# A change to a kernel

A Trainium2 kernel in raw Bass. Each change is traced through the code before it is run; then its result is given, and at the end why.

## The inputs

From the reference program:

~~~python
D_MODEL = 1024
BATCH = 1
SEQ = 512
DEPTH = 2
GRID_W = 64
CTX_LEN = 256
N_MIXERS = 2
N_A_LAYERS = (DEPTH + 1) // 2
N_B_LAYERS = DEPTH // 2
CHUNK = 64
EPS = 1e-6
N_MOD = 6
A_HEADS = 8
A_DK = D_MODEL // 16
A_DV = D_MODEL // 8
A_PROJ = 2 * A_HEADS * A_DK + 2 * A_HEADS * A_DV + 4 * A_HEADS
CONV_W = 5
B_HEADS = 8
B_DK = D_MODEL // B_HEADS
B_DV = D_MODEL // B_HEADS
B_PROJ = 2 * B_HEADS * B_DK + 2 * B_HEADS * B_DV
ROPE_BASE = 10000.0
N_EXPERTS = 16
EXPERT_FF = D_MODEL
CAPACITY_FACTOR = 2
DEPTH_2 = 1
MIX_WIDTH = D_MODEL
DA_HEADS = 4
DA_QK_DIM = 64
DA_V_DIM = 2 * DA_QK_DIM
DA_WIDTH = DA_HEADS * DA_V_DIM
GLA_HEADS = 4
GLA_V_DIM = 64
GLA_K_DIM = GLA_V_DIM // 2
GLA_WIDTH = GLA_HEADS * GLA_V_DIM
GLA_GATE_RANK = 16
GLA_GATE_NORM = 16.0
GLA_CHUNK = 64
POOL_WINDOWS = (2, 4, 8, 16)
POOL_GROUPS = 4
POOL_WIDTH = MIX_WIDTH - DA_WIDTH - GLA_WIDTH
POOL_GROUP_DIM = POOL_WIDTH // POOL_GROUPS
DA_Q_COLS = DA_HEADS * 2 * DA_QK_DIM
DA_V_COLS = DA_WIDTH
def setup_inputs(seed=0):
    out = dict(first_inputs(seed))
    for name, value in second_inputs(seed + 1).items():
        if name != "x":
            out[name + "_2"] = value
    return out
def setup_inputs(seed=0):
    import zlib
    import numpy as np
    out = dict(_drawn_inputs(seed))
    spreads = {}
    factors = {'norm_mix_g': 4.553,
     'norm_ffn_g': 4.888,
     'mlstm_conv_b': 8.0,
     'mlstm_igate_b': 8.0,
     'mlstm_head_norm_g': 5.833,
     'ret_group_norm_g': 8.0,
     'lambda_vecs_2': 5.166,
     'gla_gate_b_2': 5.596}
    for name, (base, spread) in spreads.items():
        noise = np.random.default_rng([zlib.crc32(name.encode()), seed]).standard_normal(out[name].shape)
        drawn = base * np.exp(spread * noise) if base else spread * noise
        out[name] = jnp.asarray(drawn.astype(out[name].dtype))
    for name, factor in factors.items():
        out[name] = (out[name] * factor).astype(out[name].dtype)
    return out
~~~

## The kernel

This version passes the check below. Parts that the changes do not touch are left out, as marked.

~~~python
from contextlib import ExitStack
import numpy as np
import concourse.bass as bass
from concourse import mybir
F32 = mybir.dt.float32
U32 = mybir.dt.uint32
ACT = mybir.ActivationFunctionType
ALU = mybir.AluOpType
AX_X = mybir.AxisListType.X
P = 128
D = 1024
KT = D // P
LAT, CTX = 512, 256
TOK = LAT + CTX
LT, CT = LAT // P, CTX // P
TT = LT + CT
# ... lines 17 to 20 left out
A_DK, DV = 64, 128
CONV_W = 5
EXPERTS = 16
CAP_LAT, CAP_CTX = 2 * LAT // EXPERTS, 2 * CTX // EXPERTS
GROUP = 32
CHUNK_COLS = 256
# ... lines 27 to 44 left out
BOTH = ((0, LAT), (LAT, TOK))
LATENT = ((0, LAT),)
class Signals:
    AT_ONCE = 70
    over = []
    def __init__(self, nc, stage):
        self.nc, self.stage, self.by_name = nc, stage, {}
    def __getitem__(self, name):
        if name not in self.by_name:
            self.by_name[name] = self.nc.alloc_semaphore(f"{self.stage}_{name}")
        return self.by_name[name]
    def release(self):
        Signals.over.extend(self.by_name.values())
        if len(Signals.over) >= Signals.AT_ONCE:
            Signals.clear(self.nc)
    @staticmethod
    def clear(nc):
        nc.clear_and_free_semaphores(list(Signals.over))
        Signals.over.clear()
        nc.all_engine_barrier()
def keep_awake(pe, K, bank, n):
    for _ in range(n):
        pe.matmul(bank[:, 0:P], K.ident[:], K.ones[:], start=True, stop=True, skip_group_check=True)
class Steps:
    def __init__(self, eng, sem, at=0):
        self.eng, self.sem, self.at = eng, sem, at
    def __call__(self, ins):
        self.at += 1
        ins.then_inc(self.sem, 1)
        self.eng.wait_ge(self.sem, self.at)
# ... lines 75 to 79 left out
        self.sumsq = sb("sumsq", [P, TOK])
# ... lines 81 to 83 left out
        self.gain = sb("gain", [P, DEPTH, 2, 2, KT, 1])
        self.cond = sb("cond", [P, KT, 32])
        self.ident = sb("ident", [P, P])
        self.ones = sb("ones", [P, P])
        self.router = sb("router", [P, DEPTH, KT, EXPERTS])
        self.router_landed = nc.alloc_semaphore("router_landed")
    def col(self, name, n=0):
        return self.vec[:, VEC_AT[name] + n, :]
    def cols(self, name, n):
        at = VEC_AT[name]
        return self.vec[:, at:at + n, 0]
def square_sums(ctx, nc, K, name, parts, ready, sq=None, pairs=False, open_end=False):
    if sq is None:
        sq = ctx.enter_context(nc.sbuf_tensor(f"{name}_sq", [P, 2, TOK], F32))
    def squares(act, sig, c=None):
        if open_end:
            which = [u for u in (2 * c - 2, 2 * c - 1) if u >= 0]
        elif pairs:
            which = [u for u in ((2 * c - 2, 2 * c - 1) if c < len(parts) // 2 - 1 else range(2 * c - 2, 2 * c + 2)) if u >= 0]
        else:
            which = range(len(parts))
        for u in which:
            k, a, b = parts[u]
            ready(act, sig, u)
            if u >= 2:
                act.wait_ge(sig["sq_summed"], u - 1)
            act.activation(sq[:, u % 2, a:b], K.x[:, k, a:b], ACT.Square).then_inc(sig["sq_squared"], 1)
    def sums(pool, sig):
        step = Steps(pool, sig["sq_summed"])
        for u, (k, a, b) in enumerate(parts):
            pool.wait_ge(sig["sq_squared"], u + 1)
            if k == 0:
                step(pool.tensor_copy(K.sumsq[:, a:b], sq[:, u % 2, a:b]))
            else:
                step(pool.tensor_tensor(K.sumsq[:, a:b], K.sumsq[:, a:b], sq[:, u % 2, a:b], ALU.add))
    return squares, sums
class Feed:
    SLOTS = 4
    def __init__(self, nc, ctx, name, layers, slots=None):
        self.layers = layers
        self.first = [0]
        for w, _, _ in layers:
            self.first.append(self.first[-1] + w.shape[0])
        words = max(kt * cols for _, kt, cols in layers)
        self.slots = slots
        if slots is None:
            self.slots = ctx.enter_context(nc.sbuf_tensor(f"{name}_slots", [P, self.SLOTS, words], F32))
        self.sig = Signals(nc, name)
        self.landed = [self.sig[f"landed_{s}"] for s in range(self.SLOTS)]
        self.at = 0
        self.asked = 0
    def place(self, g):
        layer = max(n for n in range(len(self.layers)) if self.first[n] <= g)
# ... lines 137 to 139 left out
    def slot(self, c, layer=None):
        layer = self.at if layer is None else layer
        _, kt, cols = self.layers[layer]
        return self.slots[:, (self.first[layer] + c) % self.SLOTS, 0:kt * cols].rearrange("p (k n) -> p k n", k=kt)
    def fill(self, sp, free, limit=None, layer=None):
        at = self.at if layer is None else layer
# ... lines 146 to 152 left out
    def wait(self, eng, c, layer=None):
        g = self.first[self.at if layer is None else layer] + c
        eng.wait_ge(self.landed[g % self.SLOTS], 16 * (g // self.SLOTS + 1))
    def done(self):
        self.at += 1
    def release(self):
        self.sig.release()
class Modulations:
    def __init__(self, nc, ctx, K, dram, sig, name, parts):
        sb = lambda n, s: ctx.enter_context(nc.sbuf_tensor(f"{name}_{n}", s, F32))
        pb = lambda n, s: ctx.enter_context(nc.psum_tensor(f"{name}_{n}", s, F32))
        self.K, self.dram, self.sig, self.parts = K, dram, sig, parts
        self.w = sb("ada_w", [P, KT, D])
        self.row = sb("ada_row", [P, D // 4])
        self.ps, self.ps_t = pb("ada_ps", [P, 512]), pb("ada_pst", [P, 512])
    def products(self, pe, n, landed):
        sig = self.sig
# ... lines 170 to 183 left out
    def finish(self, dve, n):
        sig, K = self.sig, self.K
        layer, part = self.parts[n]
        dve.wait_ge(sig["ada_turned"], n + 1)
        turned = self.ps_t[:, 0:2 * P].rearrange("p (b c r) -> p c b r", b=2, c=4)
        at = VEC_AT["ada_b"] + layer * 48 + part * KT
        bias = K.vec[:, at:at + KT, 0].rearrange("p (c b) -> p c b", b=2)
# ... lines 191 to 202 left out
class SideModulations(Modulations):
    PIECES = 4
    def __init__(self, nc, ctx, K, dram, sig, name, parts, room=None, rooms=None):
        sb = lambda n, s: ctx.enter_context(nc.sbuf_tensor(f"{name}_{n}", s, F32))
        self.K, self.dram, self.sig, self.parts = K, dram, sig, parts
        self.rooms = rooms or [(sb("ada_w", [P, 2, D])[:] if room is None else room).rearrange("p q (c n) -> p q c n", c=4)]
        self.row = sb("ada_row", [P, D // 4])
        self.bank = bank = ctx.enter_context(nc.psum_tensor(f"{name}_ada_ps", [P, 512], F32))
        self.ps, self.ps_t = bank[:, 0:256], bank[:, 256:512]
    def load(self, eng, m):
# ... lines 213 to 215 left out
        layer, part = self.parts[m // self.PIECES]
# ... lines 217 to 220 left out
        sig = self.sig
# ... lines 222 to 232 left out
    def turn(self, pe, n):
# ... lines 234 to 240 left out
class LateShift:
    CUTS = ((0, 4), (4, 6), (6, 8))
    def __init__(self, nc, K, dram, sixth, last):
        self.K, self.dram, self.sig, self.rooms = K, dram, Signals(nc, "late"), (sixth, last)
    def tile(self, k):
        return self.rooms[0][:, k] if k < 6 else self.rooms[1][:, k - 6]
    def load(self, eng):
# ... lines 248 to 253 left out
        sig = self.sig
# ... lines 255 to 268 left out
    def finish(self, dve):
        K = self.K
        dve.wait_ge(self.sig["turned"], 1)
        turned = self.ps_t.rearrange("p (b c r) -> p c b r", b=2, c=4)
        bias = K.cols("ada_b", KT).rearrange("p (c b) -> p c b", b=2)
        for r in range(2):
            ins = dve.tensor_tensor(K.mod[:, 0, r, 0:KT, 0].rearrange("p (c b) -> p c b", b=2), turned[:, :, :, r], bias, ALU.add)
        ins.then_inc(self.sig["made"], 1)
def first_stage(nc, K, dram, prefetch):
    sig = Signals(nc, "first")
    with ExitStack() as ctx:
# ... lines 280 to 282 left out
        root = K.total[:, 0:TT, 0]
        halves = ((0, KT // 2), (KT // 2, KT))
        with nc.Block() as block:
# ... lines 286 to 296 left out
            def _(act):
# ... lines 298 to 302 left out
                for k in range(KT):
                    if k % 4 == 0:
                        act.wait_ge(sig[f"x_{k // 4}"], 16)
                    act.activation(K.h[:, k], K.x[:, k], ACT.Square).then_inc(sig["squared"], 1)
                act.wait_ge(sig["summed"], 1)
                act.activation(K.sumsq[:], ps_q[:, 0:TOK], ACT.Copy).then_inc(sig["kept"], 1)
                act.wait_ge(sig["columns"], 1)
                act.activation(root, ps_c[:, 0:TT], ACT.Sqrt, bias=K.col("eps"), scale=1.0 / (32 * D)).then_inc(sig["root"], 1)
            @block.gpsimd
            def _(pool):
                pool.memset(K.ones[:], 1.0).then_inc(sig["ones"], 1)
            @block.tensor
            def _(pe):
                pe.wait_ge(sig["ones"], 1)
# ... lines 317 to 328 left out
                pe.wait_ge(sig["ident"], 16)
                mods.products(pe, 0, lambda k: pe.wait_ge(sig[f"w_{k // 4}"], 16) if k % 4 == 0 else None)
            @block.vector
            def _(dve):
                dve.memset(K.cond[:], 0.0).then_inc(sig["cleared"], 1)
                dve.wait_ge(sig["vec"], 16)
                dve.wait_ge(sig["root"], 1)
                dve.reciprocal(root, root)
                mods.evacuate(dve, 0)
    sig.release()
class Seven:
    FIRST, LATER, SPREAD = (1, 2, 5, 6, 7, 3, 4), (1, 6, 5, 7, 2, 3, 4), (1, 5, 2, 6, 7, 3, 4)
# ... lines 341 to 347 stand in the diff
        if prev:
            prev.next = self
            ps = prev.ps
        self.nc, self.K, self.feed, self.rhs, self.sums, self.evacuate = nc, K, feed, rhs, sums, evacuate
        self.make, self.by_token, self.mods, self.on_scalar = make, by_token, mods, on_scalar
        self.after, self.beside, self.limit, self.norm, self.awake, self.late = after, beside or {}, limit, norm, awake, late
        self.pair = by_token or cols == P
        self.half, self.hk = rhs.shape[2] // 2, kt // 2
        self.width = cols if self.pair else cols // 2
        self.groups = feed.layers[self.layer][0].shape[0] // (2 if self.pair else 1)
        self.per = self.half // P if by_token else 1
        self.items = [(g, t) for g in range(self.groups) for t in range(self.per)]
        self.N = self.width if by_token else self.half
        self.sig = Signals(nc, name)
        piece_at = ((1, 5, 9, 13), (21, 25, 29, 33)) if by_token else ((1, 3, 5, 8), (15, 17, 19, 22))
        self.piece_after = {divmod(at, 7): 4 * n + p for n in range(len(mods)) for p, at in enumerate(piece_at[n])}
        self.turned_in = {(3 * n + 2 if by_token else 2 * n + 1): n for n in range(len(mods))}
        self.lead = lead
# ... lines 366 to 375 stand in the diff
        self.side = SideModulations(nc, ctx, K, dram, self.sig, name, mods) if mods else None
        self.apart = isinstance(norm, Norm) and norm.given
        if norm:
            norm.begin(nc, ctx, self.sig, name, self.ps[:, 3:5].rearrange("p b n -> p (b n)"), self.ps[:, 5])
            if isinstance(norm, Norm) and norm.late:
                norm.late.borrow(self.side.row, self.side.bank)
        if late:
            late.begin(nc, ctx, self.sig, name)
    def order(self, c):
        if c == 0 and self.prev:
            return self.first_order or self.LATER
        if c in {c for c, _ in self.lead} or c == 0 and self.late:
            return self.SPREAD
        return self.FIRST if c == 0 else self.LATER
    def made(self, c, p):
        return self.issued.index((c, p)) + 1
    def done(self, c):
        return max(self.made(c, p) for p in range(1, 8))
# ... lines 394 to 400 stand in the diff
            return self.feed.slot(2 * g + i, self.layer)[:, rows, 0:self.width]
        return self.feed.slot(g, self.layer)[:, rows, i * self.width:(i + 1) * self.width]
    def bank(self, c, n):
        return self.ps[:, 6 if n == 3 else 3 * ((c + self.shift) % 2) + n, 0:self.N]
    def passed(self, eng, name, c):
        if c >= 0:
            eng.wait_ge(self.sig[name], c + 1)
        elif self.prev:
            eng.wait_ge(self.prev.sig[name], len(self.prev.items) + c + 1)
    def passed_u(self, eng, c, n):
        if c >= 0:
            eng.wait_ge(self.sig["u"], 2 * c + n)
        elif self.prev:
            eng.wait_ge(self.prev.sig["u"], 2 * (len(self.prev.items) + c) + n)
    def used(self, eng, g):
        if g >= 0:
            eng.wait_ge(self.sig["product"], self.done(self.per * (g + 1) - 1))
        elif self.prev:
            eng.wait_ge(self.prev.sig["product"], self.prev.done(self.prev.per * (self.prev.groups + g + 1) - 1))
    def second(self, c):
        return self.ps[:, 5, 0:self.N] if self.apart and c == 0 else self.bank(c, 0)
    def arrived(self, eng, g):
        for c in ((2 * g, 2 * g + 1) if self.pair else (g,)):
            self.feed.wait(eng, c, self.layer)
    def sync(self, sp):
        sig, feed, beside, limit = self.sig, self.feed, self.beside, self.limit
# ... lines 427 to 431 left out
        for c, (g, t) in enumerate(self.items):
            if "sync_with" in beside:
                beside["sync_with"](sp, c, lambda: sp.wait_ge(sig["product"], self.done(c - 1)))
# ... lines 435 to 438 left out
            if t == self.per - 1 and feed.asked < (limit or feed.first[-1]):
                sp.wait_ge(sig["product"], self.done(c))
# ... lines 441 to 443 left out
    def gpsimd(self, pool):
        if "gpsimd" in self.beside:
            self.beside["gpsimd"](pool, self.sig)
    def product(self, pe, c, p):
        sig, make, apart, K = self.sig, self.make, self.apart, self.K
        T1, T2, T3, T4 = self.sums
        g, t = self.items[c]
        A, B = self.A, self.B
        s1, s2, s4 = self.sums_of(g)
        b, w, x, begin = {1: (0, A(g, 0, 0), B(0, 0), True), 6: (3, s2, T2, True), 5: (1, s1, T1, True),
# ... lines 454 to 496 left out
        at = self.order(c).index(p)
        if (c, at) in self.piece_after:
# ... lines 499 to 503 left out
    def tensor(self, pe):
        if "tensor" in self.beside:
            self.beside["tensor"](pe, self.sig)
        awake_first, awake_end = self.awake
        if self.norm:
            self.norm.tensor(pe)
            keep_awake(pe, self.K, self.ps[:, 6], awake_first)
        for c, p in self.issued[len(self.lead):]:
            self.product(pe, c, p)
        if awake_end:
            pe.wait_ge(self.sig["u"], 2 * len(self.items) - 1)
            keep_awake(pe, self.K, self.ps[:, 6], awake_end)
    def scalar(self, act):
        sig, apart = self.sig, self.apart
# ... lines 518 to 540 left out
        sig, A = self.sig, self.A
# ... lines 542 to 550 left out
    def first_sum(self, dve):
        dve.tensor_tensor(self.sums[0], self.B(0, 1), self.B(0, 0), ALU.subtract).then_inc(self.sig["t"], 1)
    def vector(self, dve):
        sig, B, norm, per = self.sig, self.B, self.norm, self.per
        T1, T2, T3, T4 = self.sums
        first, fifth, U, V = self.first, self.fifth, self.U, self.V
        bank, made = self.bank, self.made
        step = Steps(dve, sig["dve"])
# ... lines 559 to 566 left out
        if self.late:
            self.late.wait(dve, KT - 1)
        if self.make:
# ... lines 570 to 572 left out
            dve.tensor_tensor(T2, B(1, 1), T1, ALU.subtract).then_inc(sig["t"], 1)
            dve.tensor_tensor(T3, B(1, 1), B(0, 1), ALU.subtract).then_inc(sig["t"], 1)
            dve.wait_ge(sig["t"], 2)
            dve.tensor_tensor(T4, B(1, 0), T2, ALU.subtract).then_inc(sig["t"], 1)
        if "vector" in self.beside:
            self.beside["vector"](dve, sig)
        for c, (g, t) in enumerate(self.items):
# ... lines 580 to 585 left out
            dve.wait_ge(sig["product"], made(c, 6))
            dve.wait_ge(sig["kept"], 2 * c + 1)
            self.passed(dve, "c21", c - 1)
            dve.tensor_tensor(U, bank(c, 3), first, ALU.add).then_inc(sig["u"], 1)
            dve.wait_ge(sig["kept"], 2 * c + 2)
            dve.wait_ge(sig["u"], 2 * c + 1)
            self.passed(dve, "c22", c - 1)
            dve.tensor_tensor(V, U, fifth, ALU.add).then_inc(sig["u"], 1)
            dve.wait_ge(sig["u"], 2 * c + 2)
            dve.wait_ge(sig["product"], made(c, 7))
            put(1, 1, bank(c, 2), V).then_inc(sig["c22"], 1)
            if self.late and c == 0:
                self.late.vector(dve)
            if c in self.turned_in:
                self.side.keep_row(dve, self.turned_in[c])
            if t == 0 and g + 1 < self.groups:
# ... lines 602 to 607 stand in the diff
            dve.wait_ge(sig["product"], made(c, 3))
            put(0, 1, bank(c, 1), U).then_inc(sig["c12"], 1)
            if c in self.turned_in:
                self.side.finish(dve, self.turned_in[c])
            dve.wait_ge(sig["product"], made(c, 4))
            put(1, 0, bank(c, 2), U).then_inc(sig["c21"], 1)
            if self.after:
                self.after(dve, sig, c)
    def release(self):
        self.feed.done()
        self.sig.release()
def in_turn(nc, *stages):
# ... lines 620 to 640 left out
    for S in stages:
        S.release()
def seven(nc, K, dram, name, feed, rhs, sums, evacuate, **how):
    with ExitStack() as ctx:
        in_turn(nc, Seven(nc, ctx, K, dram, name, feed, rhs, sums, evacuate, **how))
def four_sums(*rooms):
    out = []
    for room, n, half in rooms:
# ... lines 649 to 651 left out
def tails(K):
    return [t[:, k:k + 4, LAT:TOK] for t in (K.x, K.h) for k in (0, 4)]
def silu_behind(out, width):
    def first(act, n, a, b, psum):
        return act.activation(out[:, n, a:b], psum, ACT.Silu)
    def others(act, sig, c):
        act.wait_ge(sig["c12"], c + 1)
        act.activation(out[:, 2 * c, width // 2:width], out[:, 2 * c, width // 2:width], ACT.Silu)
        act.wait_ge(sig["c21"], c + 1)
        act.activation(out[:, 2 * c + 1, 0:width], out[:, 2 * c + 1, 0:width], ACT.Silu)
    return first, others
def add_into(out):
    return lambda dve, step, n, a, b, psum, extra: plus(dve, out[:, n, a:b], psum, extra)
# ... lines 665 to 668 left out
class Norm:
    def __init__(self, K, segments, gain, shift, given=False, late=None):
        self.K, self.segments, self.gain, self.shift, self.given, self.late = K, segments, gain, shift, given, late
        self.tiles = segments[-1][1] // P
    def begin(self, nc, ctx, sig, name, ps, columns):
        self.sig, self.ps, self.columns = sig, ps, columns
        sb = lambda n, s: ctx.enter_context(nc.sbuf_tensor(f"{name}_{n}", s, F32))
        self.root = sb("norm_root", [P, TT])
        self.diag = self.K.sumsq[:].rearrange("p (t i) -> p t i", i=P)
    def wait(self, eng, k):
        eng.wait_ge(self.sig["normed"], k + 1)
    def tensor(self, pe):
        K, sig = self.K, self.sig
        if not self.given:
            for t in range(self.tiles):
                mm = pe.matmul(self.columns[:, t:t + 1], K.sumsq[:, t * P:(t + 1) * P], K.ones[:, 0:1], start=True, stop=True)
            mm.then_inc(sig["norm_summed"], 1)
        pe.wait_ge(sig["norm_diag"], 1)
        for a, b in self.segments:
            mm = pe.matmul(self.ps[:, a:b], K.ones[:], self.K.sumsq[:, a:b], start=True, stop=True)
        mm.then_inc(sig["norm_spread"], 1)
        if self.late:
            self.late.tensor(pe)
    def scalar(self, act, meanwhile=None):
        K, sig = self.K, self.sig
        if not self.given:
            act.wait_ge(sig["norm_summed"], 1)
            act.activation(self.root[:, 0:self.tiles], self.columns[:, 0:self.tiles], ACT.Sqrt, bias=K.col("eps"),
                           scale=1.0 / D).then_inc(sig["norm_root"], 1)
# ... lines 698 to 708 left out
        K, sig, n = self.K, self.sig, self.tiles
# ... lines 710 to 727 left out
class DoubleNorm:
    def __init__(self, K, once):
        self.K, self.once = K, once
    def begin(self, nc, ctx, sig, name, ps, columns):
        self.sig, self.ps = sig, ps
        sb = lambda n, s: ctx.enter_context(nc.sbuf_tensor(f"{name}_{n}", s, F32))
        self.mean, self.s, self.gains = sb("norm_mean", [P, LT]), sb("norm_s", [P, LT]), sb("norm_gains", [P, KT, 1])
        self.diag = sb("norm_diag", [P, 2, LT, P])
    def wait(self, eng, k):
        eng.wait_ge(self.sig["normed"], k + 1)
    def tensor(self, pe):
        for n in range(2):
            pe.wait_ge(self.sig["norm_diag"], n + 1)
            pe.matmul(self.ps[:, n * LAT:(n + 1) * LAT], self.K.ones[:], self.diag[:, n].rearrange("p t i -> p (t i)"),
                      start=True, stop=True).then_inc(self.sig["norm_spread"], 1)
    def scalar(self, act):
        K, sig = self.K, self.sig
        act.wait_ge(sig["norm_mean"], 1)
        act.activation(self.s[:], self.mean[:], ACT.Sqrt, bias=K.col("eps"), scale=1.0 / D).then_inc(sig["norm_root"], 1)
        act.wait_ge(sig["norm_spread"], 2)
        act.activation(self.once[:], self.ps[:, LAT:2 * LAT], ACT.Copy).then_inc(sig["once"], 1)
    def vector(self, dve):
        K, sig = self.K, self.sig
        step = Steps(dve, sig["norm_dve"])
        r = K.total[:, 0:LT, 0]
        spread = lambda col: (K.ident[:].unsqueeze(1).to_broadcast([P, LT, P]), col.unsqueeze(2).to_broadcast([P, LT, P]))
        step(dve.tensor_tensor(self.mean[:], K.total[:, 0:LT, 1], r, ALU.mult))
        dve.tensor_tensor(self.mean[:], self.mean[:], r, ALU.mult).then_inc(sig["norm_mean"], 1)
        step(dve.tensor_tensor(self.gains[:, :, 0], K.cols("final_g", KT), K.cols("attn_norm_g", KT), ALU.mult))
        dve.wait_ge(sig["norm_root"], 1)
        step(dve.reciprocal(self.s[:], self.s[:]))
        step(dve.tensor_tensor(self.s[:], self.s[:], r, ALU.mult))
        dve.tensor_tensor(self.diag[:, 0], *spread(self.s[:]), ALU.mult).then_inc(sig["norm_diag"], 1)
        dve.tensor_tensor(self.diag[:, 1], *spread(r), ALU.mult).then_inc(sig["norm_diag"], 1)
        dve.wait_ge(sig["norm_spread"], 1)
        for k in range(KT):
# ... lines 764 to 769 stand in the diff
def sums_beside(ctx, nc, K, name, width, upto=KT):
    squares, sums = square_sums(ctx, nc, K, name, [(k, 0, width) for k in range(upto)],
                                lambda eng, sig, u: eng.wait_ge(sig["c12" if u % 2 == 0 else "c21"], u // 2 + 1), pairs=True,
                                open_end=upto < KT)
    return {"scalar": squares, "gpsimd": sums}
def add_gated(K, layer, part):
    def evacuate(dve, step, n, a, b, psum, extra):
        cuts = [a] + [LAT] * (a < LAT < b) + [b]
        for a0, b0 in zip(cuts, cuts[1:]):
            gate = K.mod[:, layer, int(a0 >= LAT), (3 * part + 2) * KT + n, :]
            xv = K.x[:, n, a0:b0]
            if extra is not None:
# ... lines 782 to 791 left out
def log_sigmoid_on_scalar(act, sig, key, y):
    act.wait_ge(sig[key + "_abs"], 1)
    act.activation(y, y, ACT.Exp, scale=-1.0).then_inc(sig[key + "_exp"], 1)
    act.wait_ge(sig[key + "_exp"], 1)
    act.activation(y, y, ACT.Ln, bias=1.0).then_inc(sig[key + "_log"], 1)
COPIES = 4
GATE, UP, DOWN = 0, 1, 2
def route(nc, K, dram, layer, nt, streams, sorting, sorting_landed, ids, shift_rows, xs, xs_made, next_gather,
          prefetch, prefetch_into_h):
    name = f"route{layer}"
    T = nt * P
    sig = Signals(nc, name)
    router = K.router[:, layer]
    with ExitStack() as ctx:
# ... lines 806 to 811 left out
        scaled = even[:, 0:len(streams) * KT * EXPERTS].rearrange("p (r k e) -> p r k e", k=KT, e=EXPERTS)
        offset = sb("offset", [EXPERTS, 2])
        aff = sb("aff", [P, nt, EXPERTS])
        root, top, total = sb("root", [P, nt]), sb("top", [P, nt]), sb("total", [P, nt])
        R = 2 * EXPERTS * COPIES
        G = nt // 2
        blocks = (slice(0, COPIES), slice(COPIES // 2, COPIES))
        at = len(streams) * KT * EXPERTS
# ... lines 820 to 827 left out
        at = (2 * LT + nt - LT) * GROUP
# ... lines 829 to 847 left out
        with nc.Block(no_gpsimd_drain=True) as block:
# ... lines 849 to 855 left out
            def _(pe):
# ... lines 857 to 879 left out
                def turn_h(u):
                    tt, half = units[u]
# ... lines 882 to 895 left out
                for r in range(len(streams)):
                    for k in range(KT):
                        q, half = k // 2, k % 2
# ... lines 899 to 925 left out
            def _(act):
                def gain(k):
                    for r, (t0, t1, _, _) in enumerate(streams):
                        ins = act.activation(K.h[:, k, t0 * P:t1 * P], K.x[:, k, t0 * P:t1 * P], ACT.Copy,
                                             scale=K.gain[:, layer, 1, r, k, :])
                    ins.then_inc(sig["gained"], 1)
# ... lines 932 to 1038 left out
                    dve.tensor_scalar(ids["rows"][:, groups], turned[0][:, groups], 4.0, K.col("quarter", r), ALU.mult,
                                      ALU.add).then_inc(sig["ids"], 1)
# ... lines 1041 to 1053 left out
    parts, at = [], 0
# ... lines 1055 to 1058 left out
class Experts:
    BESIDE = (((), (0, 1, 2), (3, 4, 11), (5, 6, 12)), ((0, 1, 2, 3, 4, 5, 6, 19), (10,), (11,), (12,)))
    def __init__(self, nc, K, dram, layer, room, slots):
        self.layer, self.room, self.SLOTS, self.dram = layer, room, slots, dram
        self.sig = Signals(nc, f"moe{layer}")
# ... lines 1064 to 1071 left out
        self.late = (slots - 1,) if layer == 1 else ()
# ... lines 1073 to 1075 left out
        order = [(0, GATE)]
# ... lines 1077 to 1086 left out
        at = self.slot(n)
        return self.homes[at] if at < self.SLOTS else self.guests[at - self.SLOTS]
    def wait(self, pe, n):
        slot, loads = self.landing[n]
        pe.wait_ge(self.landed[slot], 16 * loads)
    def load(self, sp, n, count=1):
        source, at = self.source[n], self.slot(n)
# ... lines 1094 to 1119 left out
        early = [n for part in self.BESIDE[self.layer] for n in part]
# ... lines 1121 to 1126 left out
def experts_stage(nc, K, dram, layer, segments, W):
# ... lines 1128 to 1130 left out
    G = ns // GROUP
# ... lines 1132 to 1134 left out
    QUARTER = D // 4
# ... lines 1136 to 1138 left out
    with ExitStack() as ctx:
# ... lines 1140 to 1145 left out
        sig = W.sig
        sorting = sb("sorting", [P, 2 + 3 * EXPERTS])
        rows = K.sumsq[:].rearrange("p (g n) -> p g n", g=G) if both else sb("rows", [P, G, QUARTER])[:]
# ... lines 1149 to 1158 left out
        with ExitStack() as sub:
            sbs = lambda n, s: sub.enter_context(nc.sbuf_tensor(f"{name}_{n}", s, F32))
# ... lines 1161 to 1465 left out
                        dve.tensor_tensor(weigh[:, :, 1], K.cols("final_g", KT), K.cols("final_g", KT),
                                          ALU.mult).then_inc(sig["weigh"], 1)
# ... lines 1468 to 1530 left out
    rows = slice(32 * d, 32 * d + HEADS)
# ... lines 1532 to 1568 left out
        for n, u, rows in ((0, 0, gate_rows[:, 0]), (0, 1, gate_rows[:, 2]), (1, 0, weights[:, 1])):
# ... lines 1570 to 1586 left out
        for kind, (t, bias) in enumerate(((ig, "ig_b"), (fg, "fg_b"))):
# ... lines 1588 to 1614 left out
        dve.sem_inc(sig["rows"], 1)
# ... lines 1616 to 1637 left out
def mlstm_values(nc, K, dram, feed, qk, v, o, gate_rows, gate_tok, gate_w, gate_w_landed, chunks, o_slots):
    _, kt, cols = feed.layers[feed.at]
    pairs = feed.chunks() * TT // 2
    BUFFERS = 3
    sig = Signals(nc, "v")
# ... lines 1643 to 1652 left out
        product = lambda u: ps[:, u % BUFFERS].rearrange("p (m n) -> p m n", m=2)
# ... lines 1654 to 1730 left out
def convolve(K, qk, conv, dve, sig, c, before=0):
# ... lines 1732 to 1755 left out
    sig = chunks["sig"]
# ... lines 1757 to 1768 left out
    sig, E = chunks["sig"], chunks["E"]
    act.wait_ge(sig["masked"], h + 1)
    for t in tiles:
        at = slice(t * P, (t + 1) * P)
# ... lines 1773 to 1776 left out
    sig, W = chunks["sig"], chunks["W"]
# ... lines 1778 to 1782 left out
    sig, E, W, decay = (chunks[n] for n in ("sig", "E", "W", "decay"))
# ... lines 1784 to 1800 left out
        half = lambda h: slice(A_DK * (h % 2), A_DK * (h % 2 + 1))
# ... lines 1802 to 1940 left out
                def first(h, q):
                    n = unit(h, q)
                    act.wait_ge(sig["r"], n + 1)
                    for b in range(2):
                        ins = act.activation(y[h][:, 2 * q + b], out(n)[:, b, 0, 0:DV], ACT.Copy, scale=r[:, n % 2, b, 0:1])
                    ins.then_inc(sig["first"], 1)
                def squares(h, tiles):
                    act.wait_ge(sig["normed"], unit(h, 3))
                    for t in tiles:
                        if h:
                            act.wait_ge(sig["squared"], TT * (h - 1) + t + 1)
                        act.activation(K.sumsq[:, tile(t)], y[h][:, t], ACT.Square, accum_out=ss[:, h, t:t + 1]
                                       ).then_inc(sig["squared"], 1)
# ... lines 1954 to 2102 left out
def mlstm_layer(nc, K, dram, W):
    with ExitStack() as ctx:
        sb = lambda n, s: ctx.enter_context(nc.sbuf_tensor(n, s, F32))
        gate_room, qk_room, v, o, slots = words_of(W.room, *MLSTM_ROOMS)
# ... lines 2107 to 2113 left out
        feed = Feed(nc, ctx, "feed_m", [(dram[n], KT, CHUNK_COLS) for n in ("mlstm_qk", "mlstm_v", "mlstm_w_out")],
                    slots.rearrange("p (s n) -> p s n", s=Feed.SLOTS))
# ... lines 2116 to 2118 left out
        with ExitStack() as sub:
            sbs = lambda n, s: sub.enter_context(nc.sbuf_tensor(f"mlstm_{n}", s, F32))
# ... lines 2121 to 2134 left out
        late = LateShift(nc, K, dram, v_flat[:, 0:6 * D].rearrange("p (k n) -> p k n", k=6),
                         gate_flat[:, 0:2 * D].rearrange("p (k n) -> p k n", k=2))
# ... lines 2137 to 2163 left out
            def silu(act, sig, c):
                if c >= 1:
                    act.wait_ge(sig["conv"], PER_PAIR * c)
                    conv_silu(K, qk, act, c - 1)
# ... lines 2168 to 2172 left out
    def __init__(self, nc, ctx, dram):
        sb = lambda n, s: ctx.enter_context(nc.sbuf_tensor(f"rope_{n}", s, F32))
        self.dram = dram
        self.cos, self.sin, self.swapped = sb("cos", [P, LAT]), sb("sin", [P, LAT]), sb("swapped", [P, 2, 4, LAT])
# ... lines 2177 to 2186 left out
        step = Steps(dve, sig["rope"], 3 * u)
        wide = lambda t: t[:].unsqueeze(1).to_broadcast([P, 4, LAT])
# ... lines 2189 to 2214 left out
RETENTION_ROOMS = (HEADS * LAT, TT * D, HEADS * LAT, HEADS * TOK, Feed.SLOTS * KT * CHUNK_COLS)
def retention_layer(nc, K, dram, W):
    SCALE = DV ** -0.5
    NT = 5 * P + 4
    with ExitStack() as ctx:
        sb = lambda n, s: ctx.enter_context(nc.sbuf_tensor(f"ret_{n}", s, F32))
        q, v, g, k, slots = words_of(W.room, *RETENTION_ROOMS)
        feed = Feed(nc, ctx, "feed_r", [(dram[n], KT, CHUNK_COLS) for n in ("ret_k", "ret_v", "ret_q", "ret_g", "ret_w_out")],
                    slots.rearrange("p (s n) -> p s n", s=Feed.SLOTS))
# ... lines 2224 to 2307 left out
        with ExitStack() as sub:
            sbs = lambda n, s: sub.enter_context(nc.sbuf_tensor(f"reta_{n}", s, F32))
# ... lines 2310 to 2322 left out
            FIRST, LAST = LT, LT + 1
# ... lines 2324 to 2568 left out
def hybrid_tables(nc, ctx, dram, mixed):
    sb = lambda n, s: ctx.enter_context(nc.sbuf_tensor(f"hyt_{n}", s, F32))
    NB = 5 * P
    T = {"w_lr": sb("w_lr", [P, KT, 32]), "gla_gate_w": sb("gate_w", [P, P]), "keep": sb("keep", [P, LAT]),
# ... lines 2573 to 2590 left out
def hybrid_mixers(nc, K, dram, feed, f, v, mixed, T, sig):
    H, C, PAD = DA_HEADS, GLA_CHUNK, 16
    N, W, NB = LAT // C, GLA_HEADS * GLA_DV, 5 * P
    units = [(h, i) for h in range(H) for i in (range(LT) if h < H - 1 else reversed(range(LT)))]
    NUM = len(units)
    with ExitStack() as ctx:
# ... lines 2597 to 2618 left out
        with nc.Block() as block:
# ... lines 2620 to 2843 left out
            def _(act):
# ... lines 2845 to 2953 left out
                for part, (a, e) in enumerate(((P, LAT), (0, P))):
                    act.wait_ge(sig["last_summed"], part + 1)
                    act.activation(last_root[group(H - 1), a:e], ps[group(H - 1), (3, 5)[part], a:e], ACT.Ln,
                                   bias=K.col("eps")[group(H - 1)]).then_inc(sig["last_log"], 1)
                    act.wait_ge(sig["last_log"], part + 1)
                    act.activation(last_root[group(H - 1), a:e], last_root[group(H - 1), a:e], ACT.Exp,
                                   scale=-0.5).then_inc(sig["last_root"], 1)
# ... lines 2961 to 3085 left out
            def _(pool):
# ... lines 3087 to 3100 left out
                for g in range(4):
                    rows = slice(64 * (g % 2), 64 * (g % 2) + 64)
                    sums = (ub, ua)[g % 2]
                    step(pool.tensor_tensor(halves(sums[rows, g // 2, PAD:]), halves(sums[rows, g // 2, PAD:]),
                                            share[rows, 2 * (g // 2):2 * (g // 2) + 2], ALU.mult))
                    step(pool.tensor_tensor(ub[rows, g // 2, PAD:], sums[rows, g // 2, PAD:], f[rows, 12 + g // 2], ALU.subtract))
                pool.sem_inc(sig["pooled"], 1)
        feed.done()
def hybrid_block(nc, K, dram, out):
    def add(dve, step, n, a, b, psum, extra):
        xv = K.x[:, n, a:b]
        if extra is not None:
# ... lines 3113 to 3145 stand in the diff
            step(dve.tensor_tensor(whole, psum, extra, ALU.add))
            return dve.tensor_tensor(fv, whole, fv, ALU.mult)
        def store(act, sig, c):
            last = KT // 2 - 1
            for done in [c - 1] * (c > 0) + [c] * (c == last):
                for i, quad in enumerate(("c12", "c21")):
                    act.wait_ge(sig[quad], done + 1)
# ... lines 3153 to 3163 stand in the diff
            if c == HF // 2:
                for quad in ("c11", "c12", "c21", "c22"):
                    dve.wait_ge(sig[quad], c + 1)
                ffd.first_sum(dve)
# ... lines 3168 to 3180 stand in the diff
        K = Kept(nc, ctx)
        with nc.sbuf_tensor("room0", [P, sum(MLSTM_ROOMS)], F32) as room:
            W = Experts(nc, K, dram, 0, room[:], 14)
            mlstm_layer(nc, K, dram, W)
            experts_stage(nc, K, dram, 0, BOTH, W)
        with nc.sbuf_tensor("room1", [P, sum(RETENTION_ROOMS)], F32) as room:
            W = Experts(nc, K, dram, 1, room[:], 16)
            retention_layer(nc, K, dram, W)
            experts_stage(nc, K, dram, 1, LATENT, W)
        hybrid_block(nc, K, dram, out)
        Signals.clear(nc)
def constants():
# ... lines 3193 to 3215 left out
    wide = np.zeros((P, P), f)
# ... lines 3217 to 3254 left out
def lay_out(i):
# ... lines 3256 to 3282 left out
    for layer in range(DEPTH):
# ... lines 3284 to 3289 left out
        if layer == 1:
            last = w[EXPERTS * 3 - 1].reshape(2, 4, P, 2, D // 2).transpose(3, 0, 2, 1, 4).reshape(4, P, 2, D)
# ... lines 3292 to 3334 left out
~~~

## The check

Each version is built for the chip and then run in the instruction-level simulator with its race detector on. The run must end, and the outputs must be finite and agree with the reference within bounds. A version can fail by a data race, a semaphore race, a deadlock, NaN or inf, wrong values, a read of memory that it has not written, or a refusal by the build. The simulator fills memory that was never written with NaN and refuses most reads of bytes that still belong to an earlier tile.

## Change 1, to the kernel above

~~~diff
--- before.py
+++ after.py
@@ -341,7 +341,7 @@
     def __init__(self, nc, ctx, K, dram, name, feed, rhs, sums, evacuate, make=True, by_token=False, mods=(), on_scalar=None,
                  after=None, beside=None, limit=None, norm=None, awake=(0, 0), late=None, rooms=None, ps=None, lead=(),
                  prev=None, turn=0, ready=None, order=None):
-        self.layer = feed.at if prev is None else prev.layer + 1
+        self.layer = prev.layer + 1 if prev and prev.feed is feed else feed.at
         _, kt, cols = feed.layers[self.layer]
         self.prev, self.next, self.turn, self.ready, self.first_order = prev, None, turn, ready, order
         self.shift = (prev.shift + len(prev.items)) % 2 if prev else 0
@@ -366,10 +366,13 @@
         self.issued = list(lead) + [(c, p) for c in range(len(self.items)) for p in self.order(c) if (c, p) not in lead]
         if rooms:
             S, keep = rooms
-            self.S = S.rearrange("p (b n k w) -> p b n k w", b=2, n=3, k=self.hk)
+            if not isinstance(S, tuple):
+                S = S[:, 0:S.shape[1] // 2], S[:, S.shape[1] // 2:]
+            self.S = [t.rearrange("p (n k w) -> p n k w", n=3, k=self.hk) for t in S]
             keep = keep.rearrange("p (n t) -> p n t", n=4)[:, :, 0:self.N]
         else:
-            self.S = ctx.enter_context(nc.sbuf_tensor(f"{name}_s", [P, 2, 3, self.hk, self.width], F32))[:]
+            S = ctx.enter_context(nc.sbuf_tensor(f"{name}_s", [P, 2, 3, self.hk, self.width], F32))
+            self.S = [S[:, half] for half in range(2)]
             keep = ctx.enter_context(nc.sbuf_tensor(f"{name}_keep", [P, 4, self.N], F32))[:]
         self.first, self.fifth, self.U, self.V = (keep[:, n] for n in range(4))
         self.ps = ps if ps is not None else ctx.enter_context(nc.psum_tensor(f"{name}_ps", [P, 7, 512], F32))
@@ -394,7 +397,7 @@
     def B(self, j, i):
         return self.rhs[:, j * self.hk:(j + 1) * self.hk, i * self.half:(i + 1) * self.half]
     def sums_of(self, g):
-        return [self.S[:, (g + self.turn) % 2, n] for n in range(3)]
+        return [self.S[(g + self.turn) % 2][:, n] for n in range(3)]
     def A(self, g, i, j):
         rows = slice(j * self.hk, (j + 1) * self.hk)
         if self.pair:
@@ -602,6 +605,9 @@
                 self.weight_sums(dve, g + 1)
             elif c == len(self.items) - 1 and self.next:
                 self.next.weight_sums(dve, 0)
+                if self.next.late:
+                    self.next.late.wait(dve, self.next.hk - 1)
+                    self.next.first_sum(dve)
             if not self.on_scalar:
                 dve.wait_ge(sig["product"], made(c, 2))
                 put(0, 0, self.second(c), first if self.apart and c == 0 else None).then_inc(sig["c11"], 1)
@@ -764,6 +770,92 @@
             dve.scalar_tensor_tensor(K.h[:, k, 0:LAT], K.x[:, k, 0:LAT], self.gains[:, k, :], self.ps[:, 0:LAT],
                                      ALU.mult, ALU.mult).then_inc(sig["normed"], 1)
         dve.wait_ge(sig["once"], 1)
+class LateNorm:
+    SUMMED = KT - 2
+    def __init__(self, K, gain, scale, root, diag, sq, ready):
+        self.K, self.gain, self.scale, self.root, self.diag, self.sq, self.ready = K, gain, scale, root, diag, sq, ready
+    def begin(self, nc, ctx, sig, name):
+        self.sig = sig
+        self.bank = ctx.enter_context(nc.psum_tensor(f"{name}_norm_ps", [P, 512], F32))
+    def wait(self, eng, k):
+        eng.wait_ge(self.sig["gained"], k + 1)
+    def times_gain(self, act, k):
+        act.activation(self.K.h[:, k, 0:LAT], self.K.x[:, k, 0:LAT], ACT.Copy, scale=self.gain(k)).then_inc(self.sig["gained"], 1)
+    def tensor(self, pe, c, p):
+        K, sig = self.K, self.sig
+        if (c, p) == (0, 6):
+            pe.wait_ge(sig["late_summed"], 2)
+            for t in range(LT):
+                mm = pe.matmul(self.bank[:, t:t + 1], K.sumsq[:, t * P:(t + 1) * P], K.ones[:, 0:1], start=True, stop=True)
+            mm.then_inc(sig["late_columns"], 1)
+        if (c, p) == (0, 4):
+            pe.wait_ge(sig["late_diag"], 1)
+            pe.matmul(self.bank[:], K.ones[:], self.diag, start=True, stop=True).then_inc(sig["late_spread"], 1)
+    def scalar_begin(self, act):
+        for k in range(self.SUMMED, KT):
+            self.ready(act, k)
+            self.times_gain(act, k)
+    def scalar_squares(self, act):
+        for n, k in enumerate(range(self.SUMMED, KT)):
+            act.activation(self.sq[:, n], self.K.x[:, k, 0:LAT], ACT.Square).then_inc(self.sig["late_squared"], 1)
+    def sums(self, pool):
+        K, sig = self.K, self.sig
+        step = Steps(pool, sig["late_summed"])
+        for n in range(KT - self.SUMMED):
+            pool.wait_ge(sig["late_squared"], n + 1)
+            step(pool.tensor_tensor(K.sumsq[:, 0:LAT], K.sumsq[:, 0:LAT], self.sq[:, n], ALU.add))
+    def scalar_root(self, act):
+        act.wait_ge(self.sig["late_columns"], 1)
+        act.activation(self.root, self.bank[:, 0:LT], ACT.Sqrt, bias=self.K.col("eps"),
+                       scale=1.0 / D).then_inc(self.sig["late_root"], 1)
+    def vector(self, dve):
+        K, sig = self.K, self.sig
+        dve.wait_ge(sig["late_root"], 1)
+        dve.reciprocal(self.root, self.root).then_inc(sig["late_inverse"], 1)
+        dve.wait_ge(sig["late_inverse"], 1)
+        dve.tensor_tensor(self.diag.rearrange("p (t i) -> p t i", i=P), K.ident[:].unsqueeze(1).to_broadcast([P, LT, P]),
+                          self.root.unsqueeze(2).to_broadcast([P, LT, P]), ALU.mult).then_inc(sig["late_diag"], 1)
+    def scalar_scale(self, act):
+        act.wait_ge(self.sig["late_spread"], 1)
+        act.activation(self.scale, self.bank[:], ACT.Copy).then_inc(self.sig["late_scale"], 1)
+class ScaledGate:
+    def __init__(self, nc, ff, late, last):
+        self.ff, self.late, self.last = ff, late, last
+        self.sig = Signals(nc, "gate")
+    def rows(self, c):
+        return self.ff[:, 2 * c:2 * c + 2, :]
+    def times_scale(self, pool, c):
+        wide = self.late.scale.unsqueeze(1).to_broadcast([P, 2, LAT])
+        return pool.tensor_tensor(self.rows(c), self.rows(c), wide, ALU.mult)
+    def silu(self, act, c):
+        act.wait_ge(self.sig["scaled"], c + 1)
+        act.activation(self.rows(c), self.rows(c), ACT.Silu).then_inc(self.sig["silu"], 1)
+    def begin(self, pool, sig, c):
+        for quad in ("c11", "c22", "c12", "c21"):
+            pool.wait_ge(sig[quad], c + 1)
+        self.times_scale(pool, c).then_inc(self.sig["scaled"], 1)
+    def finish(self, pool, c):
+        pool.wait_ge(self.sig["silu"], c + 1)
+        self.times_scale(pool, c).then_inc(self.sig["gate"], 1)
+    def gpsimd(self, pool, sig):
+        self.late.sums(pool)
+        pool.wait_ge(sig["late_scale"], 1)
+        for c in range(self.last + 1):
+            self.begin(pool, sig, c)
+            if c >= 1:
+                self.finish(pool, c - 1)
+    def scalar(self, act, sig, c):
+        if c == 0:
+            self.late.scalar_scale(act)
+        else:
+            self.silu(act, c - 1)
+    def last_gpsimd(self, pool, sig):
+        self.finish(pool, self.last)
+    def last_scalar(self, act, sig, c):
+        if c == 0:
+            self.silu(act, self.last)
+    def wait(self, dve, n):
+        dve.wait_ge(self.sig["gate"], n // 2 + 1)
 def modulated_norm(K, layer, part, segments, given=False, late=None):
     return Norm(K, segments, lambda r, k: K.gain[:, layer, part, r, k, :],
                 lambda r, k: K.mod[:, layer, r, 3 * part * KT + k, :], given, late)
@@ -3113,33 +3205,52 @@
             step(dve.tensor_tensor(xv, xv, extra, ALU.add))
         return dve.tensor_tensor(xv, xv, psum, ALU.add)
     latents = K.h[:, :, 0:LAT]
-    with ExitStack() as ctx:
-        feed = Feed(nc, ctx, "feed_h", [(dram[n], KT, CHUNK_COLS) for n in ("hy_in", "hy_v", "hy_w_out")])
-        once = ctx.enter_context(nc.sbuf_tensor("hy_once", [P, LAT], F32))
-        f = ctx.enter_context(nc.sbuf_tensor("hy_f", [P, 14, LAT], F32))
-        v = ctx.enter_context(nc.sbuf_tensor("hy_v", [P, LT, 768], F32))
-        mixed = ctx.enter_context(nc.sbuf_tensor("hy_mixed", [P, KT, LAT], F32))
-        sig = Signals(nc, "hym")
-        tables = hybrid_tables(nc, ctx, dram, mixed)
-        def finish_x(dve, sig, c):
-            for k in (c + 1,) if c else (0, 1):
-                dve.scalar_tensor_tensor(K.x[:, k, 0:LAT], K.x[:, k, 0:LAT], K.col("final_g", k), once[:], ALU.mult, ALU.mult)
-        seven(nc, K, dram, "hin", feed, latents, tails(K), add_into(f), after=finish_x, norm=DoubleNorm(K, once),
-              beside={"gpsimd": lambda pool, _: tables["load"](pool, sig)})
-        hybrid_mixers(nc, K, dram, feed, f, v, mixed, tables, sig)
-        sig.release()
-        seven(nc, K, dram, "hout", feed, mixed, tails(K), add, beside=sums_beside(ctx, nc, K, "hout", LAT), awake=(0, 16))
-        feed.release()
     FT = FFN // P
     HF = FT // 2
     with ExitStack() as ctx:
-        feed = Feed(nc, ctx, "feed_f", [(dram["ffn_gate"], KT, CHUNK_COLS), (dram["ffn_up"], KT, CHUNK_COLS),
-                                        (dram["ffn_down"], FT, P)])
+        feed = Feed(nc, ctx, "feed_h", [(dram[n], KT, CHUNK_COLS) for n in ("hy_in", "hy_v", "hy_w_out")])
         ff = ctx.enter_context(nc.sbuf_tensor("ff", [P, FT, LAT], F32))
+        f, mixed = ff[:, 0:14], ff[:, 14:14 + KT]
+        with ExitStack() as early:
+            once = early.enter_context(nc.sbuf_tensor("hy_once", [P, LAT], F32))
+            v = early.enter_context(nc.sbuf_tensor("hy_v", [P, LT, 768], F32))
+            sig = Signals(nc, "hym")
+            tables = hybrid_tables(nc, early, dram, mixed)
+            def finish_x(dve, sig, c):
+                for k in (c + 1,) if c else (0, 1):
+                    dve.scalar_tensor_tensor(K.x[:, k, 0:LAT], K.x[:, k, 0:LAT], K.col("final_g", k), once[:], ALU.mult, ALU.mult)
+            seven(nc, K, dram, "hin", feed, latents, tails(K), add_into(f), after=finish_x, norm=DoubleNorm(K, once),
+                  beside={"gpsimd": lambda pool, _: tables["load"](pool, sig)})
+            hybrid_mixers(nc, K, dram, feed, f, v, mixed, tables, sig)
+            sig.release()
+        feed_f = Feed(nc, ctx, "feed_f", [(dram["ffn_gate"], KT, CHUNK_COLS), (dram["ffn_up"], KT, CHUNK_COLS),
+                                          (dram["ffn_down"], FT, P)])
+        sums = 3 * HF * P
+        s = ctx.enter_context(nc.sbuf_tensor("ff_s", [P, sums], F32))[:]
+        keep = ctx.enter_context(nc.sbuf_tensor("ff_keep", [P, 4 * LAT // 2], F32))[:]
+        small = s[:, 0:2 * 3 * KT // 2 * P]
+        after_out = feed.slots[:].rearrange("p s n -> p (s n)")
+        T1 = after_out[:, 0:HF * LAT // 2].rearrange("p (k t) -> p k t", k=HF)
+        first_half = after_out[:, HF * LAT // 2:HF * LAT // 2 + sums]
         product = ctx.enter_context(nc.sbuf_tensor("ff_product", [P, 4, LAT // 2], F32))
-        first, others = silu_behind(ff, LAT)
+        gate_scale = ctx.enter_context(nc.sbuf_tensor("ff_scale", [P, LAT], F32))[:]
+        root = ctx.enter_context(nc.sbuf_tensor("ff_root", [P, LT], F32))[:]
+        def last_of_x(act, k):
+            act.wait_ge(hout.sig["c12" if k % 2 == 0 else "c21"], k // 2 + 1)
+        late = LateNorm(K, lambda k: K.col("ffn_norm_g", k), gate_scale, root, product[:, 2:4].rearrange("p n t -> p (n t)"),
+                        ff[:, FT - 2:FT], last_of_x)
+        gate = ScaledGate(nc, ff, late, HF - 1)
+        squares, add_squares = square_sums(ctx, nc, K, "hout", [(k, 0, LAT) for k in range(KT - 2)], lambda act, sig, u: last_of_x(act, u),
+                                           sq=ff[:, 10:12], open_end=True)
+        def squares_and_gains(act, sig, c):
+            squares(act, sig, c)
+            for k in (2 * c - 2, 2 * c - 1) if c else ():
+                late.times_gain(act, k)
+        def first(act, n, a, b, psum):
+            return act.activation(ff[:, n, a:b], psum, ACT.Copy)
         def multiply(dve, step, n, a, b, psum, extra):
             fv = ff[:, n, a:b]
+            gate.wait(dve, n)
             if extra is None:
                 return dve.tensor_tensor(fv, psum, fv, ALU.mult)
             whole = product[:, 2 * (n % 2) + (a > 0)]
@@ -3153,11 +3264,6 @@
                     act.dma_start(out[:, 2 * done + i], K.x[:, 2 * done + i, 0:LAT]).then_inc(sig["stored"], 16)
             if c == last:
                 act.wait_ge(sig["stored"], 16 * KT)
-        sums = 3 * HF * P
-        s = ctx.enter_context(nc.sbuf_tensor("ff_s", [P, 2 * sums], F32))[:]
-        keep = ctx.enter_context(nc.sbuf_tensor("ff_keep", [P, 4 * LAT // 2], F32))[:]
-        small = s[:, sums:sums + 2 * 3 * KT // 2 * P]
-        T1 = ctx.enter_context(nc.sbuf_tensor("ff_t1", [P, HF, LAT // 2], F32))
         room = K.h[:].rearrange("p k t -> p (k t)")
         T2, T4 = (room[:, n * HF * LAT // 2:(n + 1) * HF * LAT // 2].rearrange("p (k t) -> p k t", k=HF) for n in range(2))
         def begin_down(dve, sig, c):
@@ -3168,13 +3274,17 @@
         def all_made(eng, c, p):
             if c == 0 and p == 2:
                 eng.wait_ge(ffu.sig["c21"], HF)
-        ffg = Seven(nc, ctx, K, dram, "ffg", feed, latents, tails(K), add_into(ff), on_scalar=first, beside={"scalar": others},
-                    norm=Norm(K, LATENT, lambda r, k: K.col("ffn_norm_g", k), None), rooms=(small, keep))
-        ffu = Seven(nc, ctx, K, dram, "ffu", feed, latents, tails(K), multiply, make=False, after=begin_down,
-                    rooms=(small, keep), prev=ffg, turn=1)
-        ffd = Seven(nc, ctx, K, dram, "ffd", feed, ff, [T1[:], T2, ff[:, 0:HF, LAT // 2:LAT], T4], add, make="begun",
-                    beside={"scalar": store}, rooms=(s, keep), prev=ffu, ready=all_made, order=Seven.SPREAD)
-        in_turn(nc, ffg, ffu, ffd)
+        hout = Seven(nc, ctx, K, dram, "hout", feed, mixed, tails(K), add, rooms=(small, keep),
+                     beside={"scalar": squares_and_gains, "gpsimd": add_squares})
+        ffg = Seven(nc, ctx, K, dram, "ffg", feed_f, latents, tails(K), add_into(ff), make="begun", on_scalar=first, late=late,
+                    beside={"scalar": gate.scalar, "gpsimd": gate.gpsimd}, rooms=(small, keep), prev=hout, order=Seven.SPREAD)
+        ffu = Seven(nc, ctx, K, dram, "ffu", feed_f, latents, tails(K), multiply, make=False, after=begin_down,
+                    beside={"scalar": gate.last_scalar, "gpsimd": gate.last_gpsimd}, rooms=(small, keep), prev=ffg, turn=1)
+        ffd = Seven(nc, ctx, K, dram, "ffd", feed_f, ff, [T1, T2, ff[:, 0:HF, LAT // 2:LAT], T4], add, make="begun",
+                    beside={"scalar": store}, rooms=((first_half, s), keep), prev=ffu, ready=all_made, order=Seven.SPREAD)
+        in_turn(nc, hout, ffg, ffu, ffd)
+        gate.sig.release()
+        feed_f.release()
         feed.release()
 def program(nc, dram, out):
     with ExitStack() as ctx:
~~~

### Trace

1. Hunks in order.
- `self.layer` takes `feed.at` when the previous stage uses another feed.
- `self.S` becomes a list of two [P, 3, hk, width] views; `rooms` may hold a tuple.
- `sums_of` indexes that list.
- `vector` adds, on the last trip with a late next stage, `late.wait(dve, hk - 1)` and `first_sum`.
- `LateNorm` (one PSUM bank, `late_*` and `gained` semaphores) and `ScaledGate` (`scaled`, `silu`, `gate`) are new.
- `hybrid_block` puts `f` and `mixed` inside `ff`, chains hout, ffg, ffu, ffd, and reuses `feed_h` slots for `T1` and `first_half`.
- `s` halves, `ff_t1` goes, and `awake=(0, 16)` goes from hout.

2. Shapes. Is `ff` tall enough? `f` is 14 tiles and `mixed` is `ff[:, 14:22]`. The line defining FFN is left out. With FT = 22, HF = 11, `begin_down` at `c == HF // 2` = 5 starts T1 over rows 0..10, and row 10 is made in trip 5, which agrees. `small` has 2·3·8//2·128 = 3072 words; each half is 1536 = 3·4·128. `sums` = 3·11·128 = 4224. `feed_h` slots hold 4·2048 = 8192 words; 2816 + 4224 = 7040 fits.

3. Space. The early part trades 28 + 16 KiB of f and mixed for a 44 KiB `ff`, so it does not grow. The late part in bytes: feed_h 32768, ff 45056, feed_f 4·2816·4 = 45056, s 16896, keep 4096, product 4096, scale 2048, root 16, together 150032. The visible `K` buffers (x and h inferred at 24576 each, sumsq 3072, cond, router, ident, ones, gain) add about 55.6 KB, plus small left-out vectors. That is roughly 203 KiB against the 208 KiB the Trainium skill's SBUF page gives as usable. The unseen lines of `Kept` prevent an exact sum, but several KiB seem to remain. PSUM: seven shared banks plus one for `LateNorm` is eight.

4. Sum buffers across stages. Turns: hout 0 with 4 groups ends on slot 1; ffg 0 starts on slot 0, ends g=10 on slot 0; ffu turn 1 starts on 1 and ends on 1; ffd starts on 0 = `first_half`. ffd's g=1 goes to `s`, over both halves of `small`. It is written in ffd trip 0 after `dve.wait_ge(sig["product"], made(c, 7))`. The TensorE page states that matmuls complete in program order, so every ffu product has finished.

5. Does the early `first_sum` overwrite a T1 that hout still reads? ffg's and hout's T1 are both `K.x[:, 0:4, LAT:TOK]`. Product 5 is T1's reader; `LATER` is (1, 6, 5, 7, 2, 3, 4). DVE has waited for `made(3, 7)`, after 5. The overwrite is ordered. T2 to T4 of ffg come after hout's c21 of trip 3, which waits for product 4, the last one.

6. Can `late.wait(dve, 3)` lock? It needs `gained` ≥ 4. ACT's hout trips give k=0,1 at c=1, k=2,3 at c=2, k=4,5 at c=3. The c=2 pair waits for c12 and c21 ≥ 2, from DVE trip 1. DVE trip 3 is not a prerequisite, so no cycle shows. The last two gains come from `scalar_begin`, waiting for c12 and c21 ≥ 4; DVE waits for `gained` 8 only in ffg.

7. Are the gains reading finished x? For even k, c11 and c12 fill tile 2c; for odd, c22 and c21. `last_of_x` waits for the later quad of each pair on DVE. `K.h[:, k, 0:LAT]` is disjoint from T3 and T4 at `LAT:TOK`, and hin's readers belong to an ended stage.

8. Square rooms. hout squares use `ff[:, 10:12]`, outside mixed. u=0,1 fill without a ring wait, u=2 waits for `sq_summed` 1, u=5 waits for 4. Late squares use `ff[:, 20:22]`, which is mixed tiles 6 and 7, read by hout's products. Does anything hold them back? `scalar_begin` waits for c21 ≥ 4, hence product 4 of trip 3, hence every hout product, provided Seven.scalar calls it before `scalar_squares`; those call lines are left out. ffg writes rows 10, 11 in trip 5 and rows 20, 21 in trip 10, while PE's (0, 6) has waited for `late_summed` 2.

9. Norm chain. ACT squares, Pool adds with `Steps`, PE columns at (0, 6), ACT root, DVE reciprocal and diag, PE spread at (0, 4), ACT scale. DVE enters `late.vector` after product 7, when (0, 6) is issued; it does not need product 4. The spread overwrites `bank` only after `late_diag`, which follows the root's read. Each link has its wait. ACT reads PSUM as F32, and Pool touches only SBUF, so operands are legal.

10. Values. h is x·gain without the reciprocal rms r. The gate becomes silu(r·g)·r, and ffu multiplies by the unscaled up product, giving silu(r·g)·(r·u). The layout of `scale` is token along the free axis, the same on all partitions through the ones matmul, which suits `unsqueeze(1).to_broadcast`.

11. Gate handshakes. Pool trip 0: waits for `late_scale` and four quads at 1, `scaled` 1. ACT trip 1: `silu` 1. Pool trip 1: `scaled` 2, then finish(0), `gate` 1. Middle trip 5: `scaled` 6, `gate` 5. Trip 10: `scaled` 11, `gate` 10. ffu DVE trip 0 needs only `gate` 1. `multiply` waits for `n // 2 + 1`, 11 for rows 20 and 21, before rewriting a row. The Pool-to-Pool reuse of a row goes through ACT and its semaphore, so the GPSIMD warning about cores is met.

12. Reused rooms. The diag lies in `product[:, 2:4]`; ffu's writes follow `gate`, which follows `late_scale` and therefore the spread's read. `T1` and `first_half` lie in feed_h slots; the first write is at ffu trip 5, long after hout's last read, and all hy_w_out chunks must have landed for hout to end. feed_f's slots may sit on `early` memory, which is freed after those stages.

13. First fill of feed_f. ffg now has a `prev` but a fresh feed with `asked` 0. hout's DVE calls `next.weight_sums(dve, 0)` on its last trip, which presumably needs chunk 0 landed. If ffg.sync fills at its start, this works, as SP has little left in hout. If the initial fill hangs on having no prev, it would stall. Lines 427 to 431 are left out and cannot decide it. Likewise the late-stage hooks in `product` and `scalar` are left out; the printed `begin`, `wait` and `vector` calls match `LateNorm`'s signatures.

14. Double start. With `make="begun"`, ffg's `t` gets 1 from `first_sum`, and the printed `wait_ge(sig["t"], 2)` then covers T2, the count ffd already uses.

15. Weighing. No printed line shows a fault. The riskiest new access is ACT's write of `ff[:, 20:22]` over mixed, closed by `last_of_x` waiting for c21 at 4. Remaining doubt lies in unseen feed and late hooks and the SBUF total. The forecast is a pass, with a deadlock as the next likeliest result.

Verdict before the run: it passes the check (chance of passing: 73 in 100).

### Result

The version passed the check. It also gave the right result on a Trainium2 chip.

## Why change 1 passed

A near version failed with a data race:

~~~text
RaceCondition: Single-core race (core 0)
READ(ff) without proper synchronization with prior op WRITE(ff) which is Pool instruction #226, but this READ is only synchronized with Pool instructions through #225.
Prior Instruction I-19911 :  PL TensorTensor wait:S[gate_silu]>=10 out=[dt.float32@ff_set+9216:[[11264, 128], [1, 1024]]] in=[dt.float32@ff_set+9216:[[11264, 128], [1, 1024]], dt.float32@ff_scale_set:[[512, 128], [0, 2], [1, 512]]] op=AluOpType.mult  update:S[gate_gate]++1
[cut]
~~~

From that version to this one:

~~~diff
--- before.py
+++ after.py
@@ -856,6 +856,5 @@
             self.silu(act, self.last)
     def wait(self, dve, n):
-        if n >= 2 * self.last:
-            dve.wait_ge(self.sig["gate"], self.last + 1)
+        dve.wait_ge(self.sig["gate"], n // 2 + 1)
 def modulated_norm(K, layer, part, segments, given=False, late=None):
     return Norm(K, segments, lambda r, k: K.gain[:, layer, part, r, k, :],
~~~

The easiest break is the handover of a gate row from Pool to ffu's `multiply` on DVE. Pool rewrites each pair of rows twice. In ffg it runs `begin(10)` and then `finish(9)`, and only `finish` increments `gate`. The line that holds is `dve.wait_ge(self.sig["gate"], n // 2 + 1)`: n = 18 or 19 needs 10, the value that `finish(9)` gives; n = 20 or 21 needs 11.

The near version waited only `if n >= 2 * self.last`, that is from n = 20. Its message names a Pool multiply at `ff_set+9216`. 9216 / 512 = 18, and 1024 elements are rows 18 and 19; `wait:S[gate_silu]>=10` marks `finish(9)`. The reader is not named; it is likely ffu's `multiply` in trip 9. It was ordered only through Pool #225, likely `begin(10)`, whose `scaled` value 11 ACT's `silu(10)` awaits. That increment precedes `finish(9)`, so it cannot cover #226.

The rule is from the message: a reader must be synchronized with Pool's instructions through the write that it reads, here #226, or a later one. The increments come from the code.

The trace in hindsight. The forecast was right. Step 11 decided it: it counts `gate` 10 after ffg and 11 in ffu, and quotes `n // 2 + 1`. It worked out the wait for rows 0, 1, 20 and 21, but not for 18 and 19, the pair in the message.

In step 3 the printed buffers give 150032 + 55552 = 205584 bytes, 200.8 KiB; "roughly 203 KiB" contains an unsized guess for the rest. Steps 8 and 13 rest on left-out lines, and step 12's "may sit on `early` memory" is a guess. The pass settles the space total, the first fill of feed_f and the late hooks for the build and simulator. The chip run gave the right result as well.

To carry over. When one engine finishes a row in place on a delayed pass and another reads it, check for every row that the reader waits for that row's last write, including the rows just before the final pair; an increment from the next row's first pass does not cover it.
